# A change to a kernel

A Trainium2 kernel in raw Bass. Each change is traced through the code before it is run; then its result is given, and at the end why.

## The inputs

From the reference program:

~~~python
D_MODEL = 2048
BATCH = 1
SEQ = 256
DEPTH = 1
MEM_LEN = 256
MEM_HEADS = 4
MEM_HEAD_DIM = D_MODEL // MEM_HEADS
SC_W = D_MODEL // 4
SC_K = 3
RW_HEAD_DIM = 64
RW_W = D_MODEL // 4
RW_HEADS = RW_W // RW_HEAD_DIM
RW_LORA_W = 96
RW_LORA_A = 96
RW_LORA_G = 256
RW_DECAY_SCALE = math.exp(-0.5)
RW_LN_EPS = 64e-5
RET_HEADS = 4
RET_DK = 128
RET_DV = 2 * RET_DK
RET_CHUNK = 128
RET_LN_EPS = 1e-5
NSA_HEADS = 8
NSA_KV_HEADS = 2
NSA_DH = 64
NSA_GROUP = NSA_HEADS // NSA_KV_HEADS
CMP_LEN = 32
CMP_STRIDE = 16
CMP_HIDDEN = 256
SEL_BLOCK = 64
SEL_TOP = 16
WINDOW = 512
Q_BLOCK = 128
FFN_DIM = 5632
FFN_K = 3
ROPE_THETA = 10000.0
EPS = 1e-6
N_BRANCH = 4
SC_SIZES = (SC_W, SC_W, SC_W)
RW_SIZES = (RW_W, RW_W, RW_W, RW_LORA_W, RW_LORA_A, RW_LORA_G)
RET_SIZES = (RET_HEADS * RET_DK, RET_HEADS * RET_DK, RET_HEADS * RET_DV, RET_HEADS * RET_DV)
NSA_SIZES = (NSA_HEADS * NSA_DH,) + (NSA_KV_HEADS * NSA_DH,) * 6 + (NSA_HEADS * 3,)
GATE_SIZES = (D_MODEL,) * N_BRANCH
~~~

The reference program's inputs, by name, type and shape:

~~~text
x: float32 [1, 256, 2048]
mem: float32 [1, 256, 2048]
positions: int32 [1, 256]
ln_mix_pre: float32 [1, 2048]
ln_mix_post: float32 [1, 2048]
ln_mem_q: float32 [1, 2048]
ln_mem_kv: float32 [1, 2048]
ln_mem_post: float32 [1, 2048]
ln_ffn_pre: float32 [1, 2048]
ln_ffn_post: float32 [1, 2048]
w_in: float32 [1, 2048, 16088]
sc_conv: float32 [1, 3, 512]
rw_mu: float32 [1, 1984]
rw_w0: float32 [1, 512]
rw_w2: float32 [1, 96, 512]
rw_a0: float32 [1, 512]
rw_a2: float32 [1, 96, 512]
rw_g2: float32 [1, 256, 512]
rw_k_k: float32 [1, 512]
rw_k_a: float32 [1, 512]
rw_r_k: float32 [1, 8, 64]
rw_lnx_g: float32 [1, 512]
rw_lnx_b: float32 [1, 512]
nsa_cmp_pos: float32 [1, 2, 32, 64]
nsa_cmp_w1: float32 [1, 2, 2048, 256]
nsa_cmp_w2: float32 [1, 2, 256, 64]
w_branch: float32 [1, 2560, 2048]
w_out: float32 [1, 2048, 2048]
mem_wq: float32 [1, 2048, 2048]
mem_wkv: float32 [1, 2048, 4096]
mem_wo: float32 [1, 2048, 2048]
ffn_w_up: float32 [1, 2048, 11264]
ffn_conv_w: float32 [1, 3, 11264]
ffn_conv_b: float32 [1, 11264]
ffn_w_down: float32 [1, 5632, 2048]
~~~

## The kernel

This version passes the check below. Parts that the changes do not touch are left out, as marked.

~~~python
import math
from contextlib import ExitStack
import numpy as np
import concourse.bass as bass
from concourse import mybir
D = 2048
T = 256
P = 128
KT = D // P
MEM_HEADS, MEM_DH = 4, 512
RW_TILES, RW_CH = 4, 64
NCH = T // RW_CH
# ... lines 13 to 67 left out
    at, out = {}, 0
    for k, v in cols.items():
        at[k] = (out, v.shape[1])
# ... lines 71 to 97 left out
M_WOUT = M_LOOP + 6 * (KT - G0_TILES)
M_MK = M_WOUT + KT
M_MV = M_MK + KT
M_WQ = M_MV + KT
M_WO = M_WQ + KT
M_UP = M_WO + KT
M_DOWN = M_UP + 2 * FT
# ... lines 105 to 110 stand in the diff
R_DOWN = M_DOWN - R_OFF
PIECES = [(FIRST, 0, 1024), (FIRST, 1024, 1024), (1 - FIRST, 0, 1024), (1 - FIRST, 1024, 512), (1 - FIRST, 1536, 512)]
def program(nc, A, const_dram, decay_dram, const_at, out):
    f32, i32 = mybir.dt.float32, mybir.dt.int32
    ALU, ACT, AX = mybir.AluOpType, mybir.ActivationFunctionType, mybir.AxisListType
    MUL, ADD, SUB, MAX, MIN = ALU.mult, ALU.add, ALU.subtract, ALU.max, ALU.min
    ctx = ExitStack()
    with ctx:
        def sb(name, shape, dt=f32):
            return ctx.enter_context(nc.sbuf_tensor(name, shape, dt))
        sems = {}
        def sem(name):
            if name not in sems:
                sems[name] = ctx.enter_context(nc.semaphore(name))
            return sems[name]
# ... lines 126 to 131 left out
        small = sb("small", [P, 400])
# ... lines 133 to 141 left out
        wsplit = [partr(8192, 2, 8, P), partr(10240, 2, 8, P), partr(4096, 2, 8, P), partr(6144, 2, 8, P)]
        H = partr(12288, KT, 2 * T)
        trig = part(20480, 2, 2, T)
        cross = part(21504, 2, T)
# ... lines 146 to 156 left out
        bank = ctx.enter_context(nc.psum_tensor("bank", [P, 2, 512], f32))
        big = bank[:, :, 0:T]
# ... lines 159 to 198 left out
        WC = small[:, 0:16]
        gtok = small[:, 32:80].rearrange("p (s c) -> p s c", s=2)
        hidK = small[:, 80:140].rearrange("p (k c) -> p k c", k=2)
        kc0, kcr, krt = small[:, 140:170], small[:, 170:200], small[:, 200:230]
        kcx = small[:, 230:290].rearrange("p (g h c) -> p g h c", g=2, h=2)
        cmx, csum = small[:, 290:306], small[:, 306:322]
        umax, unb, usum, uscl = [small[:, 338 + 4 * i:342 + 4 * i] for i in range(4)]
        ysum, ymean, root5c = small[:, 360:368].rearrange("p (s q) -> p s q", s=2), small[:, 368:370], small[:, 370:372]
        mmax, mnb, msum = [small[:, 354 + 2 * i:356 + 2 * i] for i in range(3)]
# ... lines 208 to 231 left out
        X1 = partr(22272, KT, 2 * T)
        yw, resT = part(22272, 2, D), part(26368, 2, D)
        post, junk = part(16384, D), part(21504, 2 * T)
        merged = part(30480, KT, T)
        msq = merged
        memV = part(30480, 2, D)
        pm = part(34576, 2, T)
        root5, eps5 = part(22016, T), part(34832, T)
        X2 = partr(35088, 20, 2 * T)
# ... lines 241 to 243 left out
        rawu, gtmp = part(48896, 2, T), part(49408, T)
# ... lines 245 to 250 left out
        def y_done(quad, n):
            return (sem("half_used"), 2 * (M_DOWN + 11 * quad + 10) + 2) if n else (sem("y_mm"), quad + 1)
        block = ctx.enter_context(nc.Block())
        @block.sync
        def _(sp):
            for q in range(4):
                sp.dma_start(xT[:, 4 * q:4 * q + 4, :], A["xT"][:, 4 * q:4 * q + 4, :]).then_inc(sem(f"x_loaded{q}"), 16)
            hl, split = [sem(f"half_loaded{i}") for i in range(4)], sem("lo_done")
# ... lines 259 to 292 left out
            for j in range(KT):
                load(M_WOUT + j, A["w_out"][j], one)
                if j == 1:
                    sp.wait_ge(sem("half_used"), 2 * (M_WOUT - 3) + 2)
# ... lines 297 to 305 left out
            for j in range(8, 11 * QUADS):
                if j == 8:
                    sp.wait_ge(sem("res_T"), 8)
                    sp.dma_start(post, A["post"].to_broadcast([P, D])).then_inc(sem("post_loaded"), 16)
# ... lines 310 to 315 left out
        def _(pe):
            outd, half_used, lo_done = sem("chunk_out"), sem("half_used"), sem("lo_done")
            def tokens(n, s):
                b = bank[:, s, :]
                late = n % 2
# ... lines 321 to 323 left out
                for q in range(2 * late, 2 * late + 2):
                    w = wsplit[(first + q) % 4].rearrange("p l k c -> p l (k c)").rearrange("p l (k c) -> p l k c", c=2 * P)
                    pe.wait_ge(lo_done, first + q + 1)
# ... lines 327 to 332 left out
                    if s == 1:
                        mm.then_inc(half_used, 1)
                if late and s == 0:
                    mm.then_inc(sem("rv_first"), 1)
            def mix_half(n, h):
# ... lines 338 to 348 left out
                for term in ("high", "low") if h == 0 else ("low", "high"):
                    if term == "low":
                        pe.wait_ge(lo_done, 2 * n + h + 1)
                    for k in range(8):
                        c = (MIX[n][1] // 2 * 16 + 8 * h + k) * 30
                        if term == "high":
                            dst, x = (b[:, 0:60], blk2[:, :, c:c + 30]) if what == "cmp" else (b, H[:, 8 * h + k, :])
                            mm = pe.matmul(dst, w[:, 0, k, :], x, start=h == 0 and k == 0, stop=h == 1 and k == 7,
                                           skip_group_check=True)
                        else:
                            dst, x = (b[:, 30:60], blk2[:, 0, c:c + 30]) if what == "cmp" \
                                else (b[:, T:2 * T], H[:, 8 * h + k, 0:T])
                            mm = pe.matmul(dst, w[:, 1, k, :], x, start=False, stop=False, skip_group_check=True)
                mm.then_inc(half_used, 1)
# ... lines 363 to 367 left out
            def first_low(n, h):
                pe.wait_ge(lo_done, 2 * n + h + 1)
# ... lines 370 to 590 left out
            def unit_pv(u):
# ... lines 592 to 599 left out
                for h in range(2):
# ... lines 601 to 603 left out
                    mm = pe.matmul(sm[r, 4 + q % 2, P:T], vtok[:, b, 1, 64 * g:64 * g + 64],
                                   pT[:, 512 + h * P:512 + (h + 1) * P], start=False, stop=False,
                                   skip_group_check=True)
                if b == 1:
                    mm = pe.matmul(sm[:, 4 + q % 2, 0:T], vcx[:, g, :], pcT[:, q, :], start=False, stop=True,
                                   skip_group_check=True)
# ... lines 610 to 639 left out
            for q in range(4):
# ... lines 641 to 643 left out
                if q == 1:
                    first_low(0, 0).then_inc(half_used, 1)
            first_low(0, 1).then_inc(half_used, 1)
            first_low(1, 0).then_inc(half_used, 1)
            first_low(1, 1).then_inc(half_used, 1)
# ... lines 649 to 749 left out
            prod_out = sem("prod_out")
            one = lambda k, v: v
            def high_products(m, h, at, x, k0, n, dst, start, stop=False):
                pe.wait_ge(sem("hi_done"), at(2, 2 * m + h + 1))
                w = wsplit[(2 * m + h) % 4]
                for k in range(n):
                    mm = pe.matmul(dst, w[:, 0, k, :], x[:, k0 + k, :], start=start and k == 0,
                                   stop=stop and k == n - 1, skip_group_check=True)
                return mm
            def low_products(m, h, at, x, k0, n, dst, stop):
                pe.wait_ge(lo_done, at(2, 2 * m + h + 1))
                w = wsplit[(2 * m + h) % 4]
                for k in range(n):
                    mm = pe.matmul(dst[:, T:2 * T], w[:, 1, k, :], x[:, k0 + k, 0:T], start=False,
                                   stop=stop and k == n - 1, skip_group_check=True)
                return mm
            def products(m, at, x0, k0, n0, x1, k1, n1, dst, start=True, stop=True, split=None):
                if split:
                    pe.wait_ge(sem("stream_split"), split[0])
                high_products(m, 0, at, x0, k0, n0, dst, start)
                low_products(m, 0, at, x0, k0, n0, dst, False).then_inc(half_used, 1)
                if split:
                    pe.wait_ge(sem("stream_split"), split[1])
                low_products(m, 1, at, x1, k1, n1, dst, False)
                high_products(m, 1, at, x1, k1, n1, dst, False, stop).then_inc(half_used, 1)
            def chunk(m, at, x, split=None):
                pe.wait_ge(prod_out, at(1, m - R_OFF - 1))
                products(m, at, x, 0, 8, x, 8, 8, bank[:, m % 2, :], split=split)
            def half(m, h, x, start=False, stop=False):
                high_products(m, h, one, x, 8 * h, 8, bank[:, m % 2, :], start)
                return low_products(m, h, one, x, 8 * h, 8, bank[:, m % 2, :], stop)
            def two_chunks(m, x, first, last, between):
                pe.wait_ge(prod_out, m - R_OFF - 1)
                pe.wait_ge(*first)
                half(m, 0, x, start=True).then_inc(half_used, 1)
                between[0]()
                pe.wait_ge(prod_out, m - R_OFF)
                half(m + 1, 0, x, start=True)
                between[1]()
                pe.wait_ge(*last)
                half(m, 1, x, stop=True).then_inc(half_used, 1)
                half(m + 1, 1, x, stop=True).then_inc(half_used, 2)
            def branches(m, at, pair, atp):
                for x in range(2):
                    if pair + x >= 2:
                        pe.wait_ge(sem("branch_out"), atp(pair + x - 1))
                    for h in range(2):
                        k0, n = [(8, 4), (12, 4), (0, 8), (16, 4)][2 * x + h]
                        high_products(m + x, h, at, X2, k0, n, sm[:, 2 * x + h, :], True)
                    for h in range(2):
                        k0, n = [(8, 4), (12, 4), (0, 8), (16, 4)][2 * x + h]
                        low_products(m + x, h, at, X2, k0, n, sm[:, 2 * x + h, :], True).then_inc(half_used, 1)
            def loop(base, count, x):
                with pe.Fori(0, count) as i:
                    for j in range(4):
                        chunk(base + j, lambda k, v: i * (4 * k) + v, x)
            def y_norm(value):
                pe.wait_ge(sem("y_acc"), value)
                pe.matmul(sm[:, 5, 0:T], cc("ones128"), acc, start=True, stop=True).then_inc(sem("norm_mm"), 1)
# ... lines 809 to 812 left out
            def merge(i, tiles):
                at = lambda k, v: i * (12 * k) + v
                for t in range(tiles):
                    for j in range(4):
                        m = M_LOOP + 6 * t + j
                        pe.wait_ge(prod_out, i * 8 + (4 * t + j + 1))
                        products(m, at, H, 0, 8, H, 8, 8, bank[:, j % 2, :])
# ... lines 820 to 822 left out
            merge(PAIRS, 1)
            nothing = lambda: None
            two_chunks(M_WOUT, X1, (sem("stream_split"), 2), (sem("stream_split"), 4), (nothing, nothing))
            for j in range(2, KT):
# ... lines 827 to 859 stand in the diff
                    pe.wait_ge(sem("ma_p"), h - 1)
                for s in range(2):
                    for k in range(4):
                        mm = pe.matmul(sm[:, h % 2, s * T:(s + 1) * T], qT[:, 4 * h + k, s * P:(s + 1) * P],
# ... lines 864 to 872 left out
            def values(h):
                pe.wait_ge(sem("ma_pT"), h + 1)
                if h:
                    pe.wait_ge(sem("ma_o"), h)
                for k in range(4):
                    for m in range(2):
                        mm = pe.matmul(sm[:, 3 + k // 2, k % 2 * T:k % 2 * T + T],
# ... lines 880 to 887 stand in the diff
                    scores(j // 4 - 1)
                elif j >= 4 and j % 4 == 3:
                    turned(j // 4 - 1)
            values(2)
            scores(3)
            two_chunks(M_WO, X2, (sem("ma_o"), 2), (sem("ma_o"), 4), (lambda: turned(3), lambda: values(3)))
            for j in range(2, 4):
                chunk(M_WO + j, one, X2)
            loop(M_WO + 4, 3, X2)
# ... lines 897 to 900 left out
            for q in range(4):
                pe.wait_ge(sem("stream_split"), 12 + q + 1)
                for c in range(2):
                    m = M_UP + c
                    if q == 0:
                        pe.wait_ge(prod_out, m - R_OFF - 1)
                    if q % 2 == 0:
                        pe.wait_ge(lo_done, 2 * m + q // 2 + 1)
                    w = wsplit[(2 * m + q // 2) % 4]
                    for k in range(4 * q, 4 * q + 4):
                        pe.matmul(bank[:, m % 2, :], w[:, 0, k % 8, :], X1[:, k, :], start=k == 0, stop=False,
                                  skip_group_check=True)
                    for k in range(4 * q, 4 * q + 4):
                        mm = pe.matmul(bank[:, m % 2, T:2 * T], w[:, 1, k % 8, :], X1[:, k, 0:T], start=False,
                                       stop=k == 15, skip_group_check=True)
                    if q == 1 and c == 0:
                        mm.then_inc(half_used, 1)
                    elif q == 3:
                        mm.then_inc(half_used, 1 + c)
# ... lines 920 to 924 left out
            for j in range(2, 4):
                chunk(M_UP + j, one, X1)
            loop(M_UP + 4, 21, X1)
            def down_half(quad, c, h, s):
                m = M_DOWN + 11 * quad + c
                k0 = 4 * c + 2 * h
                g, k = (gA, k0) if k0 < 8 else (gB, k0 - 8)
                w = wsplit[(2 * m + h) % 4].rearrange("p l k c -> p l (k c)").rearrange("p l (k c) -> p l k c", c=4 * P)
                if quad == 0 and s == FIRST:
                    pe.wait_ge(sem("g_split"), k0 + 2)
                if c == 0 and h == 0:
                    n = 1 if s == FIRST else 2
                    if quad == 0:
                        pe.wait_ge(prod_out, R_DOWN - 2 + n)
                    else:
                        pe.wait_ge(sem("y_out"), 2 * (quad - 1) + n)
                pe.wait_ge(lo_done, 2 * m + h + 1)
                for j in range(2):
                    x = g[:, k + j, s * P:(s + 1) * P]
                    pe.matmul(bank[:, s, :], x, w[:, 0, j, :], start=k0 + j == 0, stop=False, skip_group_check=True)
                    pe.matmul(bank[:, s, :], x, w[:, 1, j, :], start=False, stop=False, skip_group_check=True)
                    mm = pe.matmul(bank[:, s, :], g[:, k + j, T + s * P:T + (s + 1) * P], w[:, 0, j, :], start=False,
                                   stop=k0 + j == FT - 1, skip_group_check=True)
                if s != FIRST:
                    mm.then_inc(half_used, 1)
                elif c == 10 and h == 1:
                    mm.then_inc(sem("y_mm"), 1)
            def residual_T(n):
                s, quad = n % 2, n // 2
                if n >= 4:
                    pe.wait_ge(sem("res_T"), n - 3)
                for k in range(4):
                    mm = pe.matmul(sm[:, n % 4, k * P:(k + 1) * P], res[:, 4 * quad + k, s * P:(s + 1) * P], cc("ident"),
                                   start=True, stop=True)
                mm.then_inc(sem("res_T_mm"), 1)
            for quad in range(QUADS):
                for c in range(11):
                    order = [(0, FIRST), (0, 1 - FIRST), (1, FIRST), (1, 1 - FIRST)]
                    if c in (0, 10):
                        order = [(0, FIRST), (1, FIRST), (0, 1 - FIRST), (1, 1 - FIRST)]
                    for h, s in order:
                        down_half(quad, c, h, s)
                    if quad == 0 and c < 4:
# ... lines 968 to 975 left out
        def _(act):
            outd = sem("chunk_out")
            act.sem_inc(sem("prod_out"), 2)
            act.dma_start(vec[:, :], A["vec"]).then_inc(sem("gains_loaded"), 16)
            cp, idt = ACT.Copy, ACT.Identity
            def std(k):
                act.wait_ge(sem("norm_mm"), k)
                act.activation(rstd[:, :], sm[:, 5, 0:T], ACT.Sqrt, bias=small[:, 391:392], scale=1.0 / D) \
                   .then_inc(sem("norm_std"), 1)
            act.wait_ge(sem("eps_set"), 1)
            act.activation(small[:, 392:393], small[:, 391:392], ACT.Sqrt)
# ... lines 987 to 990 left out
            half_loaded, half_used = [sem(f"half_loaded{i}") for i in range(4)], sem("half_used")
            one = lambda k, v: v
            def high(m, h, at, n=8):
                act.wait_ge(half_loaded[2 * (m % 2) + h], at(8, 16 * (m // 2 + 1)))
                if m >= 2:
                    act.wait_ge(half_used, at(2, 2 * m + h - 3))
                act.activation(wsplit[(2 * m + h) % 4][:, 0, 0:n, :], raw[:, m % 2, h, 0:n, :], cp)                    .then_inc(sem("hi_done"), 1)
            def width(m, h):
                return (((4, 4), (8, 4))[m % 2])[h] if M_BR <= m < M_LOOP else 8
            high(0, 0, one)
            std(1)
            def x_high(q):
                act.wait_ge(sem("h_ready"), q + 1)
                act.activation(H[:, 4 * q:4 * q + 4, 0:T], xT[:, 4 * q:4 * q + 4, :], cp).then_inc(sem("hsplit_high"), 1)
            high(0, 1, one)
            x_high(0)
            high(1, 0, one)
            x_high(1)
            high(1, 1, one)
# ... lines 1010 to 1012 left out
            def mix_cross(n):
                what, i = MIX[n]
                if what == "rv" and i % 2 == 0:
                    act.wait_ge(sem("rv_first"), i // 2 + 1)
                else:
                    act.wait_ge(half_used, 2 * n + 2)
                if what == "cmp":
                    s, d = bank[:, n % 2, 30:60], cross[:, n % 2, 0:30]
                else:
                    s, d = bank[:, n % 2, T:2 * T], cross[:, n % 2, :]
                act.activation(d, s, cp).then_inc(sem("mix_cross"), 1)
# ... lines 1024 to 1072 left out
            def rw_gout():
                act.wait_ge(sem("rw_g_mm"), 1)
                act.activation(gl, sm[:, 0:2, :].rearrange("p b t -> p (b t)"), cp).then_inc(sem("rw_g_out"), 1)
            def wide(b, w=64):
                return sm[:, b:b + 2, :].rearrange("p b (g t) -> p (b g) t", t=w)
            def rw_v_out():
                act.wait_ge(sem("rw_s_mm"), 4)
                act.activation(g16(Vt), wide(2), cp).then_inc(sem("rw_v_out"), 1)
            def rw_c_out():
                act.wait_ge(sem("rw_s_mm"), 6)
                act.activation(g16(Ct), wide(2), cp).then_inc(sem("rw_s4_out"), 1)
            def quad(base, off):
                return sm[:, base:base + 2, off:off + 128]
            q2 = lambda a: a.rearrange("p (b t) -> p b t", b=2)
            def rw_rhs_out(c):
                act.wait_ge(sem("rw_rhs_mm"), c + 1)
                act.activation(q2(X0), quad(0, 0), cp).then_inc(sem("rw_rhs_out"), 1)
# ... lines 1090 to 1098 left out
            def rw_finish2():
                act.wait_ge(sem("rw_yc"), 2)
                act.activation(Nm, Nm, ACT.Sqrt).then_inc(sem("rw_std"), 1)
# ... lines 1102 to 1109 left out
            def nsa_vt():
                act.wait_ge(sem("nsa_vtok_mm"), 1)
                act.activation(vtok.rearrange("p b s c -> p (b s c)"), sm[:, 4, :], cp).then_inc(sem("nsa_vtok"), 1)
# ... lines 1113 to 1147 left out
            def unit_pT(u):
# ... lines 1149 to 1152 left out
                act.activation(pT[:, 512:768], sm[:, 3, 0:256], cp).then_inc(sem("nsa_pT"), 1)
                if u % 2 == 0 and u:
                    unit_o(u // 2 - 1)
            def unit_o(q):
                act.wait_ge(sem("nsa_pv_mm"), 2 * q + 2)
                act.activation(obr_nsa[:, q, :], sm[:, 4 + q % 2, 0:T], cp).then_inc(sem("nsa_o"), 1)
            def obr_high(src, n, x, name, need):
                act.wait_ge(sem(name), need)
                act.activation(X2[:, x:x + n, 0:T], src, cp).then_inc(sem("obr_high"), 1)
# ... lines 1162 to 1168 left out
            def ret_std():
                act.wait_ge(sem("ret_vector"), 3)
                act.activation(rstd4, rstd4, ACT.Sqrt).then_inc(sem("ret_scalar"), 1)
# ... lines 1172 to 1257 left out
            def cross_out(m, at, b):
                act.wait_ge(half_used, at(2, 2 * m + 2))
                act.activation(cross[:, b, :], bank[:, b, T:2 * T], cp).then_inc(sem("cross_out"), 1)
            def branch_cross(m, at, x):
                act.wait_ge(half_used, at(2, 2 * m + 2))
                act.activation(bcross[:, x], sm[:, 2 * x:2 * x + 2, T:2 * T], cp).then_inc(sem("branch_cross"), 1)
            high(M_BR + 1, 1, one, 4)
            for t in range(G0_TILES):
                for x in range(2):
                    m = M_BR + 2 * t + x
                    high(m + 2, 0, one, width(m + 2, 0))
                    branch_cross(m, one, x)
                    high(m + 2, 1, one, width(m + 2, 1))
                if t == 0:
                    g0_gates(2)
            def merged_high(q):
                act.wait_ge(sem("merged"), 4 * q + 4)
                act.activation(X1[:, 4 * q:4 * q + 4, 0:T], merged[:, 4 * q:4 * q + 4, :], cp) \
                   .then_inc(sem("stream_high"), 1)
            def merge(i, tiles):
                at = lambda k, v: i * (12 * k) + v
                for t in range(tiles):
                    for j in range(6):
                        m = M_LOOP + 6 * t + j
                        high(m + 2, 0, at)
                        if j < 4:
                            cross_out(m, at, j % 2)
                        else:
                            if j == 4:
                                act.wait_ge(sem("prod_out"), i * 8 + (2 + 4 * t + 4))
                                act.activation(gts[:, t], gts[:, t], ACT.Sigmoid).then_inc(sem("gates"), 1)
                            branch_cross(m, at, j - 4)
                        if tiles == 1 and j == 5:
                            merged_high(3)
                        high(m + 2, 1, at)
                        if tiles == 1 and j < 3:
# ... lines 1294 to 1297 left out
            def position(m, at):
                high(m + 2, 0, at)
                cross_out(m, at, m % 2)
                high(m + 2, 1, at)
            for j in range(KT):
                position(M_WOUT + j, one)
                if 2 <= j < 6:
                    q = j - 2
                    if j == 2:
                        act.wait_ge(sem("stream_split"), 4)
# ... lines 1308 to 1310 left out
                elif j == 10:
                    std(2)
                elif 11 <= j < 15:
                    q = j - 11
                    act.wait_ge(sem("mem_n"), q + 1)
                    act.activation(X2[:, 4 * q:4 * q + 4, 0:T], memn[:, 4 * q:4 * q + 4, :], cp) \
                       .then_inc(sem("stream_high"), 1)
            for j in range(KT):
                position(M_MK + j, one)
                if j == 2:
                    std(3)
                elif 4 <= j < 12 and j % 2 == 0:
# ... lines 1323 to 1326 left out
                elif j == 15:
                    std(4)
            def query_high(q):
                act.wait_ge(sem("h_ready"), 4 + q + 1)
                act.activation(X1[:, 4 * q:4 * q + 4, 0:T], yT[:, 4 * q:4 * q + 4, :], cp) \
# ... lines 1332 to 1344 left out
            def turned(h):
                act.wait_ge(sem("ma_T_mm"), h + 1)
                act.activation(pmT[:, h % 2].rearrange("p s t -> p (s t)"), sm[:, 2, :], cp).then_inc(sem("ma_pT"), 1)
            def values_high(h):
# ... lines 1349 to 1364 stand in the diff
                if j >= 8 and j % 4 == 0:
                    values_high(j // 4 - 2)
                elif j >= 4 and j % 4 == 1:
                    softmax(j // 4 - 1)
                elif j >= 4 and j % 4 == 3:
# ... lines 1370 to 1374 left out
            def y_weighted(k):
                act.activation(yT[:, k, :], yT[:, k, :], cp, scale=vv("ln_mem_post", k)).then_inc(sem("y_weighted"), 1)
            for j in range(KT):
                position(M_WO + j, one)
                if j:
                    act.wait_ge(sem("y_sq"), 16 + j)
                    y_weighted(j - 1)
            act.wait_ge(sem("norm_mm"), 5)
            act.activation(root5, sm[:, 5, 0:T], ACT.Sqrt, bias=small[:, 391:392], scale=1.0 / D) \
               .then_inc(sem("norm_std"), 1)
            y_weighted(KT - 1)
            for q in range(4):
                act.wait_ge(sem("res_ready"), 4 + q + 1)
                for k in range(4 * q, 4 * q + 4):
                    act.activation(X1[:, k, 0:T], res[:, k, :], cp, scale=vv("ln_ffn_pre", k)).then_inc(sem("res_high"), 1)
                act.activation(msq[:, 4 * q:4 * q + 4, :], res[:, 4 * q:4 * q + 4, :], ACT.Square).then_inc(sem("res_sq"), 1)
            w2, b0 = VEC_AT["ffn_conv_w"][0] + 176, VEC_AT["ffn_conv_b"][0]
            def ffn_group(i, first, g, head):
                def inner_high(p):
                    act.wait_ge(sem("ffn_product"), i * PAIR_STEP + (2 * first + p + 1))
                    gt = slice(p, p + 1) if head else bass.ds(i * PAIR_STEP + p, 1)
                    act.activation(g[:, gt, 0:T], gtmp.unsqueeze(1), cp).then_inc(sem("g_high"), 1)
                at = lambda k, v: i * (2 * PAIR_STEP * k) + v
                def last_tap(p, s):
# ... lines 1399 to 1401 left out
                    act.activation(ub[:, p % 2, s, :], rawu[:, s, :], ACT.Identity, bias=col(b0), scale=col(w2)) \
# ... lines 1403 to 1406 left out
                for p in range(PAIR_STEP):
                    m = M_UP + 4 * first + 2 * p
                    high(m + 2, 0, at)
                    if p:
                        inner_high(p - 1)
                    cross_out(m, at, 0)
                    high(m + 2, 1, at)
                    if head and p == 0:
                        cross_out(m + 1, at, 1)
                        high(m + 3, 0, at)
                        act.wait_ge(sem("norm_var"), 1)
                        act.activation(rstd[:, :], rstd[:, :], ACT.Sqrt).then_inc(sem("norm_std"), 1)
                        last_tap(p, 0)
                        high(m + 3, 1, at)
# ... lines 1421 to 1424 left out
                    high(m + 3, 0, at)
                    cross_out(m + 1, at, 1)
                    gelu(p)
                    high(m + 3, 1, at)
# ... lines 1429 to 1434 left out
            def y_square(quad, n):
                s = FIRST if n == 0 else 1 - FIRST
                act.wait_ge(*y_done(quad, n))
                if quad or n:
                    act.wait_ge(sem("y_squared"), 2 * quad + n)
                act.activation(junk, bank[:, s, :], ACT.Square, accum_out=ysum[:, s, quad:quad + 1]) \
                   .then_inc(sem("y_squared"), 1)
            def y_root(n):
                s = FIRST if n == 0 else 1 - FIRST
                act.wait_ge(sem("norm_var"), n + 3)
                act.activation(ymean[:, s:s + 1], ymean[:, s:s + 1], ACT.Sqrt, bias=small[:, 391:392], scale=1.0 / D) \
                   .then_inc(sem("y_root"), 1)
            def residual_T(n):
                s, quad = n % 2, n // 2
                act.wait_ge(sem("res_T_mm"), n + 2)
                act.activation(resT[:, s, 512 * quad:512 * quad + 512], sm[:, n % 4, :], cp, scale=root5c[:, s:s + 1]) \
                   .then_inc(sem("res_T"), 1)
# ... lines 1452 to 1470 stand in the diff
        @block.gpsimd
        def _(pool):
            count = [0]
            def link(ins):
# ... lines 1475 to 1477 left out
            pool.memset(small[:, 391:392], EPS).then_inc(sem("eps_set"), 1)
# ... lines 1479 to 1537 left out
            def y_tile(step, i, n, value, tile):
                squares, sums = y_base[step]
                pool.wait_ge(sem("prod_out"), value)
# ... lines 1541 to 1546 left out
            for j in range(KT):
                y_tile(0, 0, j, M_WOUT + j - R_OFF + 1, yT[:, j:j + 1, :])
# ... lines 1549 to 1551 left out
            pool.wait_ge(sem("prod_out"), M_WO - R_OFF)
            pool.memset(acc, 0.0).then_inc(sem("y_acc"), 1)
            for j in range(KT - 1):
                y_tile(1, 0, j, M_WO + j - R_OFF + 1, yT[:, j:j + 1, :])
# ... lines 1556 to 1572 left out
        def _(dve):
# ... lines 1574 to 1585 left out
            def scaled_quarter(dst, src, q, name, done, n):
                for k in range(4 * q, 4 * q + 4):
                    mm = stt(dst[:, k, :], src[:, k, :], vv(name, k), rstd[:, :], MUL, MUL)
                mark(mm, done, n)
            one = lambda k, v: v
            def low(m, h, at, n=8):
                dve.wait_ge(sem("hi_done"), at(2, 2 * m + h + 1))
                w = wsplit[(2 * m + h) % 4]
                tt(w[:, 1, 0:n, :], raw[:, m % 2, h, 0:n, :], w[:, 0, 0:n, :].bitcast(f32), SUB).then_inc(sem("lo_done"), 1)
# ... lines 1595 to 2044 left out
            def ma_low(h):
                s = slice(4 * h, 4 * h + 4)
                dve.wait_ge(sem("ma_o_high"), h + 1)
                tt(X2[:, s, T:2 * T], sm[:, 3:5, :].rearrange("p b (k t) -> p (b k) t", t=T),
                   X2[:, s, 0:T].bitcast(f32), SUB).then_inc(sem("ma_o"), 1)
# ... lines 2050 to 2055 stand in the diff
                ins = tt(m2, sm[:, 2 * x:2 * x + 2, 0:T], bcross[:, x], ADD)
                ins.then_inc(sem("branch_out"), 1)
                dve.wait_ge(sem("branch_out"), number)
                step(tt(m2, m2, gates[:, 2 * x:2 * x + 2, :], MUL))
            def merge_tile(tile, number, step):
# ... lines 2061 to 2063 left out
            def low_quarter(dst, src, q, need, first, done):
                s = slice(4 * q, 4 * q + 4)
                dve.wait_ge(sem(need), first + q)
                tt(dst[:, s, T:2 * T], src[:, s, :], dst[:, s, 0:T].bitcast(f32), SUB).then_inc(sem(done), 1)
            low(M_BR + 1, 1, one, 4)
# ... lines 2069 to 2073 left out
            for t in range(G0_TILES):
                for x in range(2):
                    m = M_BR + 2 * t + x
                    low(m + 2, 0, one, width(m + 2, 0))
                    dve.wait_ge(sem("g0_gates"), t + 1)
                    branch(x, 2 * t + x + 1, g0[:, t], mstep)
                    low(m + 2, 1, one, width(m + 2, 1))
                merge_tile(slice(t, t + 1), t + 1, mstep)
            def merge(i, tiles):
# ... lines 2083 to 2088 left out
                for t in range(tiles):
                    for j in range(6):
                        m = M_LOOP + 6 * t + j
                        low(m + 2, 0, at)
                        if j < 4:
                            add_cross(gts[:, t, j:j + 1, :], i * 8 + (4 * t + j + 1), j % 2)
# ... lines 2095 to 2098 left out
                        if j == 5:
                            tile = G0_TILES + t
                            tile = slice(i * 2 + tile, i * 2 + tile + 1) if tiles == 1 else bass.ds(i * 2 + tile, 1)
                            merge_tile(tile, i * 2 + (G0_TILES + t + 1), lstep)
                            if tiles == 1:
                                low_quarter(X1, merged, 3, "stream_high", 1, "stream_split")
                        low(m + 2, 1, at)
                        if tiles == 1 and j < 3:
                            low_quarter(X1, merged, j, "stream_high", 1, "stream_split")
                assert merges[0] - before == 3 * tiles
                merges[0] = before
            with dve.Fori(0, PAIRS) as i:
                merge(i, 2)
# ... lines 2112 to 2118 stand in the diff
                    mm = stt(y[:, k, :], y[:, k, :], vv(post, k), rstd[:, :], MUL, MUL)
                link(mm)
            def res_quarter(q, step, y, post):
                y_scaled(q, y, post)
                res_added(q, step, y)
# ... lines 2124 to 2126 left out
            for j in range(KT):
# ... lines 2128 to 2130 left out
                elif 11 <= j < 15:
                    scaled_quarter(memn, memn, j - 11, "ln_mem_kv", "mem_n", j - 10)
                    low_quarter(X2, memn, j - 11, "stream_high", 5, "stream_split")
            for j in range(KT):
                position(M_MK + j, one, memK[:, j:j + 1, :])
                if j == 2:
                    inv_std(3)
                    dve.wait_ge(sem("x_loaded0"), 32)
                elif 3 <= j < 11 and j % 2 == 1:
                    y_scaled(j // 2 - 1, yT, "ln_mix_post")
                elif 3 <= j < 11:
# ... lines 2142 to 2158 stand in the diff
                    for j in range(4):
                        position(base + j, lambda k, v: i * (4 * k) + v, dst[:, bass.ds(i * 4 + j, 1), :])
            def softmax(h):
                dve.wait_ge(sem("ma_s_mm"), h + 1)
# ... lines 2163 to 2169 left out
            for j in range(KT):
                position(M_WQ + j, one, qT[:, j:j + 1, :])
                if j >= 8 and j % 4 == 0:
                    ma_low(j // 4 - 2)
                elif j >= 4 and j % 4 == 1:
# ... lines 2175 to 2178 left out
            for j in range(KT):
                position(M_WO + j, one, yT[:, j:j + 1, :])
                if j == KT - 1:
                    dve.wait_ge(sem("prod_out"), M_WO + j - R_OFF + 1)
# ... lines 2183 to 2186 left out
            def res_summed(q):
                dve.wait_ge(sem("y_weighted"), 4 * q + 4)
                mark(tt(res[:, 4 * q:4 * q + 4, :], res[:, 4 * q:4 * q + 4, :], yT[:, 4 * q:4 * q + 4, :], ADD),
                     "res_ready", 4 + q + 1)
            def res_low(q):
                for k in range(4 * q, 4 * q + 4):
                    dve.wait_ge(sem("res_high"), k + 1)
                    mm = stt(X1[:, k, T:2 * T], res[:, k, :], vv("ln_ffn_pre", k), X1[:, k, 0:T].bitcast(f32), MUL, SUB)
                mm.then_inc(sem("stream_split"), 1)
# ... lines 2196 to 2206 left out
            res_summed(3)
            link(stt(eps5, root5, EPS, root5, MUL, MUL))
            res_low(3)
            w0, w1 = [VEC_AT["ffn_conv_w"][0] + 88 * j for j in range(2)]
# ... lines 2211 to 2217 stand in the diff
                def taps(p, s):
                    j = 4 * first + 2 * p + s
                    u, r = ub[:, p % 2, s, :], rawu[:, s, :]
                    col = lambda w: vec[:, w + j:w + j + 1] if head else vec[:, bass.ds(i * (2 * PAIR_STEP) + (w + j), 1)]
# ... lines 2222 to 2227 left out
                for p in range(PAIR_STEP):
                    m = M_UP + 4 * first + 2 * p
                    low(m + 2, 0, at)
                    raw_out(m, 0)
                    if head and p == 0:
                        low(m + 2, 1, at)
                        raw_out(m + 1, 1)
                        low(m + 3, 0, at)
                        dve.wait_ge(sem("norm_mm"), 6)
                        mark(stt(rstd[:, :], sm[:, 5, 0:T], 1.0 / D, eps5, MUL, ADD), "norm_var", 1)
# ... lines 2238 to 2242 left out
                        low(m + 3, 1, at)
# ... lines 2244 to 2246 left out
                    low(m + 2, 1, at)
                    taps(p, 0)
                    low(m + 3, 0, at)
                    raw_out(m + 1, 1)
                    scaled(m + 1, 1)
                    low(m + 3, 1, at)
# ... lines 2253 to 2257 left out
            def y_weighted(quad, n):
                s = FIRST if n == 0 else 1 - FIRST
                dve.wait_ge(sem("y_squared"), 2 * quad + n + 1)
                tt(yw[:, s, 512 * quad:512 * quad + 512], bank[:, s, :], post[:, 512 * quad:512 * quad + 512], MUL) \
                    .then_inc(sem("y_out"), 1)
            def y_factor(n):
                s = FIRST if n == 0 else 1 - FIRST
                dve.wait_ge(sem("y_squared"), 2 * (QUADS - 1) + n + 1)
                mark(dve.tensor_reduce(ymean[:, s:s + 1], ysum[:, s, :], AX.X, ADD), "norm_var", n + 3)
                y_weighted(QUADS - 1, n)
                dve.wait_ge(sem("y_root"), n + 1)
                link(dve.reciprocal(ymean[:, s:s + 1], ymean[:, s:s + 1]))
                dve.wait_ge(sem("y_out"), 2 * (QUADS - 1) + n + 1)
            def out_piece(n):
                s, a, w = PIECES[n]
                stt(yw[:, s, a:a + w], yw[:, s, a:a + w], ymean[:, s:s + 1], resT[:, s, a:a + w], MUL, ADD) \
                    .then_inc(sem("out_ready"), 1)
# ... lines 2275 to 2288 stand in the diff
                        dve.wait_ge(sem("res_T_mm"), 1)
                        dve.reciprocal(root5c, sm[:, 5, 0:2 * P].rearrange("p (s t) -> p s t", s=2)[:, :, 0]) \
                            .then_inc(sem("norm_var"), 1)
            y_factor(0)
# ... lines 2293 to 2297 left out
def tiles(w, m=P):
    k = w.shape[0] // P
    return w.reshape(k, P, w.shape[1] // m, m).transpose(2, 1, 0, 3).reshape(w.shape[1] // m, P, k * m)
def columns(v):
    return v.reshape(-1, P).T
def layout(x):
# ... lines 2304 to 2307 left out
    a["xT"] = x["x"][0].T.reshape(KT, P, T).transpose(1, 0, 2)
    a["memT"] = x["mem"][0].T.reshape(KT, P, T).transpose(1, 0, 2)
    a["positions"] = x["positions"]
    a["w_rw"] = np.concatenate([tiles(w_in[:, RW:RW + 1536]), tiles(w_in[:, RW + 1728:RW + 1984])])
    za = np.concatenate([w_in[:, RW + 1632:RW + 1728], w_in[:, NSA + 1280:NSA + 1304], np.zeros((D, 8), np.float32)], 1)
    a["w_zwa"] = np.concatenate([tiles(w_in[:, RW + 1536:RW + 1664]), tiles(za)])
    sc = tiles(w_in[:, :1536])
    a["w_sc"] = sc.reshape(3, 4, P, -1).transpose(1, 0, 2, 3).reshape(12, P, -1)
    a["w_nq"] = tiles(w_in[:, NSA:NSA + 512])
    a["w_kv"] = tiles(w_in[:, NSA + 512:NSA + 1280])
    a["w_rq"] = tiles(w_in[:, RET:RET + 512])
    a["w_rk"] = tiles(w_in[:, RET + 512:RET + 1024])
    rv = tiles(w_in[:, RET + 1024:RET + 2048], 2 * P)
    a["w_rv"] = rv.reshape(4, P, 2, 8 * T).transpose(0, 2, 1, 3).reshape(8, P, 8 * T)
    a["w_rg"] = tiles(w_in[:, RET + 2048:RET + 3072])
    for j in range(4):
        a[f"w_g{j}"] = tiles(w_in[:, GATE + j * D:GATE + (j + 1) * D])
    a["w_brab"] = tiles(x["w_branch"][0][:1024])
    a["w_brcd"] = tiles(x["w_branch"][0][1024:])
    a["w_cmp1"] = np.concatenate([tiles(x["nsa_cmp_w1"][0, k]) for k in range(2)])
    w2 = x["nsa_cmp_w2"][0].reshape(2, 2, P, 64).transpose(2, 0, 1, 3)
    a["w_cmp2"] = np.concatenate([np.concatenate([w2, w2], -1)[:, 0].reshape(P, 2 * P), w2[:, 1].reshape(P, P)], 1)
    a["lora_wa"] = np.stack([x["rw_w2"][0], x["rw_a2"][0]], 1)
# ... lines 2331 to 2338 stand in the diff
    a["post"] = x["ln_ffn_post"]
    mu = x["rw_mu"][0]
    parts = {k: columns(x[k][0]) for k in ("ln_mix_pre", "ln_mix_post", "ln_mem_q", "ln_mem_kv", "ln_mem_post",
                                           "ln_ffn_pre", "ln_ffn_post", "rw_w0", "rw_a0", "rw_k_k", "rw_k_a",
                                           "rw_r_k", "rw_lnx_g", "rw_lnx_b", "sc_conv")}
    parts["rw_mu"] = columns(np.concatenate([mu[:1632], z(32), mu[1632:1728], z(32), mu[1728:]]))
    parts["cmp_pos"] = x["nsa_cmp_pos"][0].reshape(2, 16, P).transpose(2, 0, 1).reshape(P, 32)
    pair = lambda v: v.reshape(-1, 2, FT, P).transpose(3, 0, 2, 1).reshape(P, -1)
# ... lines 2347 to 2350 left out
def kernel(**inputs):
# ... lines 2352 to 2360 left out
    out = nc.dram_tensor("out", (P, 2, D), mybir.dt.float32, kind="ExternalOutput").ap()
# ... lines 2362 to 2364 left out
    return np.ascontiguousarray(y.transpose(1, 0, 2).reshape(1, T, D))
~~~

## The check

Each version is built for the chip and then run in the instruction-level simulator with its race detector on. The run must end, and the outputs must be finite and agree with the reference within bounds. A version can fail by a data race, a semaphore race, a deadlock, NaN or inf, wrong values, a read of memory that it has not written, or a refusal by the build. The simulator fills memory that was never written with NaN and refuses most reads of bytes that still belong to an earlier tile. The race detector takes semaphore waits and drains, with what follows from them, as order. Queue order serves between TensorE's matmuls and transposes, except in the row-tile case below; on another engine it does not order a compute instruction's write after an earlier compute instruction's read, whatever the distance. It also counts as data races, when nothing orders them, two engines on one PSUM bank and 32-partition quadrant, reads included; two matmuls from different row tiles of one tiling mode into one bank and quadrant; and two Pool instructions in which different Q7 cores both read or both write the same 16 partitions, the cores being counted from each operand's start partition. A wait on an engine's compute instruction covers its earlier compute instructions. Most reads of SBUF or PSUM bytes last written under another tensor's name are refused, padding included.

## Change 1, to the kernel above

~~~diff
--- before.py
+++ after.py
@@ -105,6 +105,7 @@
 QUADS = 4
 M_END = M_DOWN + 11 * QUADS
 FIRST = M_DOWN % 2
+V_FIRST = M_MV % 2
 R_WOUT = 2 + 4 * (KT - G0_TILES)
 R_OFF = M_WOUT - R_WOUT
 PAIR_STEP = 4
@@ -827,33 +828,36 @@
                 chunk(M_WOUT + j, one, X1)
                 if j == 9:
                     sumsq(msq, "quarter_sums", 1, "norm_mm", 4)
-            for j in range(KT):
-                chunk(M_MK + j, one, X2, (6, 8) if j == 0 else None)
-                if j == 1:
-                    y_norm(17)
-                elif j == 14:
+            two_chunks(M_MK, X2, (sem("stream_split"), 6), (sem("stream_split"), 8), (nothing, nothing))
+            y_norm(17)
+            for j in range(2, KT):
+                chunk(M_MK + j, one, X2)
+                if j == 14:
                     sumsq(yT, "quarter_sums", 2, "norm_mm", 4)
-            def memory_values(m, late, s):
-                b = bank[:, s, :]
-                if not late:
-                    pe.wait_ge(prod_out, m - R_OFF - 1 + s)
-                for q in range(2 * late, 2 * late + 2):
-                    w = wsplit[(2 * m + q) % 4].rearrange("p l k c -> p l (k c)").rearrange("p l (k c) -> p l k c", c=2 * P)
-                    pe.wait_ge(lo_done, 2 * m + q + 1)
-                    for k in range(4):
-                        pe.matmul(b, X2[:, 4 * q + k, s * P:(s + 1) * P], w[:, :, k, :], start=q == 0 and k == 0,
-                                  stop=False, skip_group_check=True)
-                    for k in range(4):
-                        mm = pe.matmul(b[:, 0:T], X2[:, 4 * q + k, T + s * P:T + (s + 1) * P], w[:, 0, k, :],
-                                       start=False, stop=q == 3 and k == 3, skip_group_check=True)
-                    if s == 1:
-                        mm.then_inc(half_used, 1)
-                if late and s == 0:
+            def values_half(quad, c, h, s):
+                m = M_MV + 4 * quad + c
+                w = wsplit[(2 * m + h) % 4].rearrange("p l k c -> p l (k c)").rearrange("p l (k c) -> p l k c", c=4 * P)
+                if c == 0 and h == 0:
+                    pe.wait_ge(prod_out, M_MV - R_OFF + 4 * quad - (s == V_FIRST))
+                pe.wait_ge(lo_done, 2 * m + h + 1)
+                for j in range(2):
+                    k = 4 * c + 2 * h + j
+                    x = X2[:, k, s * P:(s + 1) * P]
+                    pe.matmul(bank[:, s, :], x, w[:, 0, j, :], start=k == 0, stop=False, skip_group_check=True)
+                    pe.matmul(bank[:, s, :], x, w[:, 1, j, :], start=False, stop=False, skip_group_check=True)
+                    mm = pe.matmul(bank[:, s, :], X2[:, k, T + s * P:T + (s + 1) * P], w[:, 0, j, :], start=False,
+                                   stop=k == KT - 1, skip_group_check=True)
+                if s != V_FIRST:
+                    mm.then_inc(half_used, 1)
+                elif c == 3 and h == 1:
                     mm.then_inc(sem("rv_first"), 1)
-            for j in range(0, KT, 2):
-                for late in range(2):
-                    for s in range(2):
-                        memory_values(M_MV + j, late, s)
+            for quad in range(4):
+                for c in range(4):
+                    order = [(0, V_FIRST), (0, 1 - V_FIRST), (1, V_FIRST), (1, 1 - V_FIRST)]
+                    if c in (0, 3):
+                        order = [(0, V_FIRST), (1, V_FIRST), (0, 1 - V_FIRST), (1, 1 - V_FIRST)]
+                    for h, s in order:
+                        values_half(quad, c, h, s)
             def scores(h):
                 pe.wait_ge(prod_out, M_WQ + 4 * h + 4 - R_OFF)
                 if h >= 2:
@@ -880,8 +884,9 @@
                                        memV[:, m, (4 * h + k) * P:(4 * h + k + 1) * P], pmT[:, h % 2, m, :],
                                        start=m == 0, stop=m == 1)
                 mm.then_inc(sem("ma_o_mm"), 1)
-            for j in range(KT):
-                chunk(M_WQ + j, one, X1, (10, 12) if j == 0 else None)
+            two_chunks(M_WQ, X1, (sem("stream_split"), 10), (sem("stream_split"), 12), (nothing, nothing))
+            for j in range(2, KT):
+                chunk(M_WQ + j, one, X1)
                 if j >= 4 and j % 4 == 0:
                     if j >= 8:
                         values(j // 4 - 2)
@@ -1349,16 +1354,23 @@
                 act.wait_ge(sem("ma_o_mm"), h + 1)
                 act.activation(X2[:, 4 * h:4 * h + 4, 0:T], sm[:, 3:5, :].rearrange("p b (k t) -> p (b k) t", t=T), cp) \
                    .then_inc(sem("ma_o_high"), 1)
-            for j in range(0, KT, 2):
+            def values_out(quad, n):
+                s = V_FIRST if n == 0 else 1 - V_FIRST
+                if n == 0:
+                    act.wait_ge(sem("rv_first"), 4 + quad + 1)
+                else:
+                    act.wait_ge(half_used, 2 * (M_MV + 4 * quad + 3) + 2)
+                act.activation(memV[:, s, 512 * quad:512 * quad + 512], bank[:, s, :], cp) \
+                   .then_inc(sem("prod_out"), 1 if n else 3)
+            for j in range(KT):
                 m = M_MV + j
+                if j % 4 == 3:
+                    values_out(j // 4, 0)
                 high(m + 2, 0, one)
+                if j % 4 == 3:
+                    values_out(j // 4, 1)
                 high(m + 2, 1, one)
-                act.wait_ge(sem("rv_first"), 4 + j // 2 + 1)
-                act.activation(cross[:, 0, :], bank[:, 0, T:2 * T], cp).then_inc(sem("cross_out"), 1)
-                high(m + 3, 0, one)
-                cross_out(m + 1, one, 1)
-                high(m + 3, 1, one)
-                if j in (2, 6, 10, 14):
+                if j % 4 == 3:
                     query_high(j // 4)
             for j in range(KT):
                 position(M_WQ + j, one)
@@ -1452,19 +1464,21 @@
             for quad in range(QUADS):
                 for c in range(11):
                     m = M_DOWN + 11 * quad + c
-                    if m + 2 < M_END:
-                        high(m + 2, 0, one)
                     if c == 10:
                         y_square(quad, 0)
                     if m + 2 < M_END:
-                        high(m + 2, 1, one)
+                        high(m + 2, 0, one)
                     if c == 10 and quad < QUADS - 1:
                         y_square(quad, 1)
+                    if m + 2 < M_END:
+                        high(m + 2, 1, one)
                     if quad == 0 and c < 4:
                         if c == 0:
                             act.wait_ge(sem("norm_var"), 2)
                         residual_T(2 * c)
                         residual_T(2 * c + 1)
+                    if quad == 1 and c == 0:
+                        act.activation(small[:, 392:393], small[:, 391:392], ACT.Sqrt)
             y_root(0)
             y_square(QUADS - 1, 1)
             y_root(1)
@@ -2050,6 +2064,8 @@
             def add_cross(dst, number, b):
                 dve.wait_ge(sem("cross_out"), number)
                 tt(dst, bank[:, b:b + 1, 0:T], cross[:, b:b + 1, :], ADD).then_inc(sem("prod_out"), 1)
+            def crossed(m):
+                return m - R_OFF - 1 - (KT if m >= M_WQ else 0)
             def branch(x, number, gates, step):
                 dve.wait_ge(sem("branch_cross"), number)
                 m2 = mtmp[:, 2 * x:2 * x + 2, :]
@@ -2112,7 +2128,7 @@
             merge(PAIRS, 1)
             def position(m, at, dst):
                 low(m + 2, 0, at)
-                add_cross(dst, at(1, m - R_OFF - 1), m % 2)
+                add_cross(dst, at(1, crossed(m)), m % 2)
                 low(m + 2, 1, at)
             def y_scaled(q, y, post):
                 for k in range(4 * q, 4 * q + 4):
@@ -2142,17 +2158,12 @@
                     res_added(j // 2 - 2, 0, yT)
                 elif j == 15:
                     inv_std(4)
-            for j in range(0, KT, 2):
-                m = M_MV + j
-                low(m + 2, 0, one)
-                low(m + 2, 1, one)
-                add_cross(memV[:, 0:1, j * P:(j + 2) * P], m - R_OFF - 1, 0)
-                low(m + 3, 0, one)
-                add_cross(memV[:, 1:2, j * P:(j + 2) * P], m - R_OFF, 1)
-                low(m + 3, 1, one)
-                if j in (0, 4, 8, 12):
+            for j in range(KT):
+                low(M_MV + j + 2, 0, one)
+                low(M_MV + j + 2, 1, one)
+                if j % 4 == 1:
                     scaled_quarter(yT, res, j // 4, "ln_mem_q", "h_ready", 4 + j // 4 + 1)
-                else:
+                elif j % 4 == 3:
                     low_quarter(X1, yT, j // 4, "stream_high", 9, "stream_split")
             def loop(base, dst):
                 with dve.Fori(0, 4) as i:
@@ -2211,7 +2222,7 @@
             def ffn_group(i, first, head):
                 at = lambda k, v: i * (2 * PAIR_STEP * k) + v
                 def raw_out(m, s):
-                    add_cross(rawu[:, s:s + 1, :], at(1, m - R_OFF - 1), s)
+                    add_cross(rawu[:, s:s + 1, :], at(1, crossed(m)), s)
                 def scaled(m, s):
                     dve.wait_ge(sem("prod_out"), at(1, m - R_OFF + 1))
                     tt(rawu[:, s, :], rawu[:, s, :], rstd[:, :], MUL).then_inc(sem("ffn_scaled"), 1)
@@ -2275,14 +2286,14 @@
             for quad in range(QUADS):
                 for c in range(11):
                     m = M_DOWN + 11 * quad + c
+                    if c == 10 and quad < QUADS - 1:
+                        if quad == 0:
+                            dve.wait_ge(sem("post_loaded"), 16)
+                        y_weighted(quad, 0)
                     if m + 2 < M_END:
                         low(m + 2, 0, one)
-                    if c == 10:
-                        if quad == 0:
-                            dve.wait_ge(sem("post_loaded"), 16)
-                        if quad < QUADS - 1:
-                            y_weighted(quad, 0)
-                            y_weighted(quad, 1)
+                    if c == 10 and quad < QUADS - 1:
+                        y_weighted(quad, 1)
                     if m + 2 < M_END:
                         low(m + 2, 1, one)
                     if quad == 0 and c == 0:
@@ -2331,8 +2342,7 @@
     a["lora_g"] = x["rw_g2"][0].reshape(2, P, 512).transpose(1, 0, 2)
     a["w_out"], a["w_q"], a["w_o"] = [tiles(x[k][0]) for k in ("w_out", "mem_wq", "mem_wo")]
     a["w_mk"] = tiles(x["mem_wkv"][0][:, :D])
-    mv = tiles(x["mem_wkv"][0][:, D:], 2 * P)
-    a["w_mv"] = mv.reshape(8, P, 2, 8 * T).transpose(0, 2, 1, 3).reshape(KT, P, 8 * T)
+    a["w_mv"] = x["mem_wkv"][0][:, D:].reshape(4, 4, P, 4, 4 * P).transpose(3, 0, 2, 1, 4).reshape(KT, P, 16 * P)
     up = tiles(x["ffn_w_up"][0])
     a["w_up"] = up.reshape(2, FT, P, -1).transpose(1, 0, 2, 3).reshape(2 * FT, P, -1)
     a["w_dn"] = x["ffn_w_down"][0].reshape(11, 4, P, QUADS, 4 * P).transpose(3, 0, 2, 1, 4).reshape(11 * QUADS, P, 16 * P)
~~~

### Trace

1. Hunks in order.
- Constants: adds `V_FIRST = M_MV % 2`.
- PE, MK and WQ: chunks 0 and 1 go through `two_chunks` with `stream_split` 6/8 and 10/12.
- PE, MV: `memory_values` becomes `values_half`. Four chunks fill a 512-column quad, token half s in bank s; semaphores `prod_out`, `lo_done`, `half_used`, `rv_first`.
- ACT, MV: `values_out` copies a bank to `memV` and adds 3 or 1 to `prod_out`; `cross_out` is gone there; `query_high` moves to j%4==3.
- ACT, down: `y_square` moves ahead of the `high` calls; a Sqrt into `small[:, 392:393]` is added.
- DVE: `crossed(m)` subtracts KT from M_WQ on; MV loses `add_cross`; `scaled_quarter` and `low_quarter` move to j%4==1 and 3; `y_weighted` moves earlier.
- Host: `w_mv` has a new layout.

2. Parity. M_MV, M_WQ and M_DOWN differ by 16, 16 and 16+88, all even, so V_FIRST equals M_WQ%2 and M_MK%2. The ffn code reads bank 0 for M_UP, which PE put in `m % 2`, so M_UP is even and V_FIRST is 0.

3. `w_mv` layout. Does the chunk match its x? `reshape(4, 4, P, 4, 4 * P).transpose(3, 0, 2, 1, 4)` gives [quad, c, p, kk, 512], input row (4c+kk)*128+p, flattened to 16 rows of [P, 2048], the former shape. Half h holds 1024 values, kk = 2h and 2h+1. The view `c=4 * P` gives j = 0, 1 by 512, and `k = 4 * c + 2 * h + j`. For c=3, h=1, j=1, k=15 and kk=3. The products are hi·hi, hi·lo and lo·hi, each 512 fp32 columns, one bank. Columns 512*quad land at `memV[:, s, 512 * quad:...]`, and the reader takes head h at (4h+k)*P. Values agree. `start=k == 0` occurs once per bank and quad.

4. `prod_out`. After chunk m it stands at m-R_OFF+1. Let B = M_MV-R_OFF.
- Quad 0: s=0 waits B-1 (M_MV-2 drained, bank 0); s=1 waits B (M_MV-1, bank 1).
- `values_out(0,0)` adds 3, giving B+3; `(0,1)` gives B+4. Quad 1 waits B+3 for bank 0 and B+4 for bank 1.
- Quad 3 ends at B+15, then B+16. `two_chunks(M_WQ)` waits M_WQ-R_OFF-1 = B+15 for bank 0 and B+16 for bank 1.

Each wait names the copy that emptied its bank.

5. Can increments from DVE and ACT mix? ACT's first one in MV follows `rv_first` 5, raised at c=3, h=1, s=0. In queue order PE had by then passed the s=1 wait at B, so every DVE increment of MK is in. DVE's next one, for M_WQ, waits `cross_out`, which ACT issues after `values_out(3,1)`, and a wait on an engine's compute instruction covers its earlier compute instructions. No wait can be met two ways.

6. `rv_first` and `half_used`. The rv mix leaves `rv_first` at 4 (its waits are i//2+1); the quads raise it to 5..8, matching `4 + quad + 1`. `half_used` rises on s=1 only, twice per chunk. In c=0 the order is (0,0),(1,0),(0,1),(1,1): both token halves have read slot h0 when 2m+1 arrives. Middle chunks run (0,0),(0,1) then the increment, also safe. `high(m+2,0)` waits 2m+1 and `high(m+2,1)` waits 2m+2, so the wsplit slots are free.

7. `cross_out` numbers. MV formerly made 16 of them; `crossed` subtracts KT for m >= M_WQ, and MK keeps its old number. The loop stride still applies through `at`. `position` and `raw_out` both use it. Any `cross_out` wait in left-out lines cannot be checked.

8. Deadlock in MV, quad q. At j=4q+3 ACT's `values_out(q,0)` needs PE at chunk 4q+3, h=1, whose split ACT made at j=4q+1; DVE's `low` for it precedes `scaled_quarter`. Then `high(m+2,0)` needs (0,1) of c=3, which PE issues without waiting for ACT. `values_out(q,1)` needs 2m+2, also independent. PE's next quad needs the split of chunk 4q+4, made at j=4q+2, before the block. `query_high(q)` waits `h_ready` 4+q+1, marked by DVE at j=4q+1, behind nothing later. DVE at j=4q+3 finishes both `low` calls, for which ACT has issued both `high` calls, and then waits `stream_high` 9+q from `query_high`. At q=3, `stream_split` reaches 12, as `two_chunks(M_WQ)` wants. No cycle.

9. `two_chunks` for MK. Is PE's early demand for chunk m+1 satisfied? Both halves of M_MK+1 are split in `position(M_WOUT + 15)`, whose `half_used` waits concern M_WOUT+15 only. `stream_split` 8 comes at WOUT j=14. Increments go 2m+1, 2m+2, 2m+4; `high(m+3,0)` waits 2m+3 and `high(m+3,1)` 2m+4, both after all reads. The two chunks use different banks. `y_norm(17)` stays after chunk 1.

10. `memV` now written by ACT. It shares 30480..34576 with `merged`/`msq`. DVE's reads in `low_quarter` raised `stream_split` to 4, which PE waited for at M_WOUT; PE's own `sumsq(msq, ...)` is earlier in its queue; the chain reaches ACT through `rv_first`. ACT's own earlier read, `merged_high`, is carried by `stream_high` to DVE and back the same way. PE reads `memV` after `prod_out` B+16 and later `ma_pT`, both behind the copies. PSUM to SBUF on ACT in fp32 is legal.

11. Does DVE lose an order with the removed `add_cross` waits? Bank and `cross` are no longer touched by it there. `scaled_quarter` on `yT` stands behind `inv_std(4)`, and PE's last printed read of `yT` feeds ACT's `std(4)`. X1's low halves wait `stream_high`, behind PE's WOUT reads. `cross` is rewritten at M_WQ after `half_used`, and PE had waited for the DVE reads of MK.

12. Down, quad 0, c=10. ACT `y_square(0,0)` waits `y_mm` 1, which needs splits made at c=8. `high(m+2,0)` needs 2m+1; `y_square(0,1)` needs 2m+2, as does `high(m+2,1)`. DVE: `y_weighted(0,0)` waits `y_squared` 1, `low(m+2,0)`, `y_weighted(0,1)` waits 2, `low(m+2,1)`. The order mirrors ACT's. PE's first chunk of quad 1 has its splits from c=9 and waits `y_out` 1, 2. ACT and DVE take each bank in turn, ordered by `y_squared`. `post_loaded` depends on `res_T` 8, reached at c=3. At quad 3 the `m + 2 < M_END` tests skip the splits and `y_factor` does the weighting.

13. Added Sqrt at quad 1, c=0. It reads column 391, set behind `eps_set`, and writes 392, last written in print by ACT at the start, with many `half_used` round trips between. A use of 392 in left-out lines cannot be seen; no printed line reads it.

14. Weighing. Bank reuse, counts, layout and waits agree for first, middle and last quads. The riskiest new access is ACT's `memV` and bank traffic while PE refills; it is closed by `pe.wait_ge(prod_out, M_MV - R_OFF + 4 * quad - (s == V_FIRST))`. The forecast is a pass, with left-out users of `cross_out` as the remaining doubt.

Verdict before the run: it passes the check (chance of passing: 87 in 100).

### Result

The version passed the check. It also gave the right result on a Trainium2 chip.

## Why change 1 passed

A near version deadlocked:

~~~text
DeadlockException: Deadlock detected!
simulate(): machine quiescent with 21 timeline(s) still parked — deadlock:
  core 0 I-12105: parked on SemWait { wait: SyncWait { sync_type: semaphore, id: 114, ant_name: Some("half_used"), wait_mode: sem_ge_imm, wait_value: Some(425), wait_reg: None }, receive_overhead_ns: 8 }
  core 0 I-13436: parked on SemWait { wait: SyncWait { sync_type: semaphore, id: 184, ant_name: Some("prod_out"), wait_mode: sem_ge_imm, wait_value: Some(118), wait_reg: None }, receive_overhead_ns: 35 }
[cut]
~~~

From that version to this one:

~~~diff
--- before.py
+++ after.py
@@ -2065,4 +2065,6 @@
                 dve.wait_ge(sem("cross_out"), number)
                 tt(dst, bank[:, b:b + 1, 0:T], cross[:, b:b + 1, :], ADD).then_inc(sem("prod_out"), 1)
+            def crossed(m):
+                return m - R_OFF - 1 - (KT if m >= M_WQ else 0)
             def branch(x, number, gates, step):
                 dve.wait_ge(sem("branch_cross"), number)
@@ -2127,5 +2129,5 @@
             def position(m, at, dst):
                 low(m + 2, 0, at)
-                add_cross(dst, at(1, m - R_OFF - 1), m % 2)
+                add_cross(dst, at(1, crossed(m)), m % 2)
                 low(m + 2, 1, at)
             def y_scaled(q, y, post):
@@ -2221,5 +2223,5 @@
                 at = lambda k, v: i * (2 * PAIR_STEP * k) + v
                 def raw_out(m, s):
-                    add_cross(rawu[:, s:s + 1, :], at(1, m - R_OFF - 1), s)
+                    add_cross(rawu[:, s:s + 1, :], at(1, crossed(m)), s)
                 def scaled(m, s):
                     dve.wait_ge(sem("prod_out"), at(1, m - R_OFF + 1))
~~~

`values_out` copies the memory-value banks straight to `memV`, so that phase no longer raises `cross_out`; it used to raise it KT = 16 times. Every later `add_cross` still waits for an absolute count. The line that keeps it right is `return m - R_OFF - 1 - (KT if m >= M_WQ else 0)`, used by `position` and `raw_out`.

The near version waits for `m - R_OFF - 1`. After the M_MK chunks `cross_out` stands at M_MV-R_OFF-2. ACT can add two, for M_WQ and M_WQ+1, reaching M_MV-R_OFF. DVE's first M_WQ wait asks for M_MV-R_OFF+15, which is 15 short. DVE never raises `prod_out` for M_WQ and never issues `low(M_WQ + 2, 1)`, so PE cannot run chunk M_WQ+2.

The message shows two parked waits and cuts the rest; DVE's own wait is not among those printed. The `half_used` 425 wait is likely ACT's `high(M_WQ + 4, 0)`, whose target 2m+h-3 is odd. The `prod_out` 118 wait is probably a later consumer of the missing increments. The deciding rule comes from the code: a wait for more increments than are ever issued never ends.

The trace in hindsight. The forecast was right. Step 7 decided it: it counts 16 `cross_out` increments gone and checks that `crossed` subtracts KT in both `position` and `raw_out`. No step's conclusion here is false; step 2 lists its gaps loosely, since M_DOWN lies 16+16+88 = 120 above M_WQ, which is even all the same. The counts in steps 4, 6, 8 and 9 recompute as stated: B+3 and B+4 after quad 0, B+16 at the end, `stream_split` 12, and increments to 2m+1, 2m+2, 2m+4.

Steps 7 and 13 left open users of `cross_out` and of column 392 in left-out lines; step 11 leans on `inv_std(4)`, whose body is left out. The pass finds no fault from these in the simulator, and the chip gave the right result. Step 14 ranked the bank reuse as riskiest, while the near version broke at the count of step 7.

To carry over. When a change removes a phase's increments of a semaphore that later phases wait on by absolute number, recount the first later wait against the increments still issued, and check that every later user takes the same correction.
